# A change to a kernel

A Trainium2 kernel in raw Bass. Each change is traced through the code before it is run; then its result is given, and at the end why.

## The inputs

From the reference program:

~~~python
D_MODEL = 1024
BATCH = 1
SEQ = 256
DEPTH = 2
GRID_W = 64
MEM_LEN = 256
HEAD_DIM = 64
Q_BLOCK = 128
ROPE_THETA = 10000.0
LN_EPS = 1e-5
RMS_EPS = 1e-6
NA_HEADS = 4
NA_ROWS = 8
NA_COLS = 16
GQA_HEADS = 8
GQA_KV_HEADS = 2
GQA_GROUP = GQA_HEADS // GQA_KV_HEADS
MLA_HEADS = 4
MLA_Q_RANK = 256
MLA_KV_RANK = 128
MLA_NOPE = 64
MLA_ROPE = 32
MLA_V = 64
N_BRANCH = 3
A_WIDTH = NA_HEADS * HEAD_DIM
B_WIDTH = GQA_HEADS * HEAD_DIM
C_WIDTH = MLA_HEADS * MLA_V
IN_SPLITS = (A_WIDTH, A_WIDTH, A_WIDTH,
             B_WIDTH, GQA_KV_HEADS * HEAD_DIM, GQA_KV_HEADS * HEAD_DIM,
             MLA_Q_RANK, MLA_KV_RANK, MLA_ROPE,
             N_BRANCH * D_MODEL)
IN_COLS = sum(IN_SPLITS)
MEM_HEADS = 4
MEM_HEAD_DIM = D_MODEL // MEM_HEADS
D_FF = ((8 * D_MODEL // 3 + 127) // 128) * 128
N_EXPERTS = 8
TOP_K = 2
N_DENSE = (DEPTH + 1) // 2
N_MOE = DEPTH // 2
ALPHA = (2 * DEPTH) ** 0.25
BETA = (8 * DEPTH) ** -0.25
ATT_HEADS = D_MODEL // HEAD_DIM
MAX_REACH = 2048
def setup_inputs(seed=0):
    out = dict(first_inputs(seed))
    for name, value in second_inputs(seed + 1).items():
        if name != "x":
            out[name + "_2"] = value
    return out
def setup_inputs(seed=0):
    import zlib
    import numpy as np
    out = dict(_drawn_inputs(seed))
    spreads = {}
    factors = {'na_rpb': 2.83,
     'gqa_q_norm': 8.0,
     'gqa_k_norm': 8.0,
     'mla_q_norm': 4.377,
     'mla_kv_norm': 3.814,
     'ssm_a_re_2': 200.0,
     'ssm_glu_b_2': 8.0,
     'ssm_a_im_2': 30.76,
     'ssm_log_dt_2': 34.648,
     'ssm_b_re_2': 42.792,
     'ssm_b_im_2': 42.856,
     'ssm_c_re_2': 43.44,
     'ssm_c_im_2': 42.568}
    for name, (base, spread) in spreads.items():
        noise = np.random.default_rng([zlib.crc32(name.encode()), seed]).standard_normal(out[name].shape)
        drawn = base * np.exp(spread * noise) if base else spread * noise
        out[name] = jnp.asarray(drawn.astype(out[name].dtype))
    for name, factor in factors.items():
        out[name] = (out[name] * factor).astype(out[name].dtype)
    return out
~~~

## The kernel

This version passes the check below. Parts that the changes do not touch are left out, as marked.

~~~python
import itertools
from contextlib import ExitStack, contextmanager
import numpy as np
import concourse.bass as bass
from concourse import mybir
ALU = mybir.AluOpType
ACT = mybir.ActivationFunctionType
F32 = mybir.dt.float32
U32 = mybir.dt.uint32
AX = mybir.AxisListType
P = 128
T = 256
NT = T // P
D = 1024
KD = D // P
DEPTH = 2
GRID_W = 64
# ... lines 18 to 21 left out
NA_HEADS, NA_COLS = 4, 16
# ... lines 23 to 25 left out
MEM_HEADS, MEM_HD = 4, 256
D_FF = ((8 * D // 3 + 127) // 128) * 128
KF = D_FF // P
N_EXPERTS = 8
ALPHA = (2 * DEPTH) ** 0.25
# ... lines 31 to 33 left out
Z_WIDTHS = [512, 512, 416, 512] + [512] * 6
# ... lines 35 to 43 left out
EVEN_IN, EVEN_OUT = 5120, 1536
# ... lines 45 to 52 left out
SLOT = 4096
NSLOT = 5
HID_CHUNKS = D_FF // 256
# ... lines 56 to 58 left out
SHARED = GROUP - 1
FEW = PASSES * QUAD
SLOTS = PASSES * P
FEW_DOWN = [4, 4, 4, 4, 4, 2]
# ... lines 63 to 83 left out
        self.eng, self.sems = eng, sems
# ... lines 85 to 89 left out
    def at(self, name, count):
        return self.sems(name), self.value(name, count)
    def next(self, name, k=1):
        self.seen[name] = self.seen.get(name, 0) + k
        return self.at(name, self.seen[name])
    def passed(self, name, k=1):
        self.seen[name] = self.seen.get(name, 0) + k
    @contextmanager
    def loop(self, n, per):
        before = dict(self.seen)
# ... lines 100 to 110 left out
    def __init__(self, name, n, views, filled="banks_filled", uses=0):
        self.name, self.n, self.views, self.filled = name, n, views, filled
        self.next, self.uses = 0, [uses] * n
        self.order = list(range(n))
    def emptied(self, b):
        return f"{self.name}{b}_emptied"
def program(nc, d, out, stop=None):
    ctx = ExitStack()
    with ctx:
# ... lines 120 to 122 left out
        def sems(name):
            if name not in sem_table:
                sem_table[name] = ctx.enter_context(nc.semaphore(name))
            return sem_table[name]
        weights = sb("weights", [P, NSLOT, SLOT])
        h = sb("h", [P, NT, D])
        hT = sb("hT", [P, KD, T])
        big_flat = sb("big", [P, NT * EVEN_IN])
        att = sb("att", [P, 6144])
        prob = sb("prob", [P, 2, NT, T])
        probT = sb("probT", [P, 2, NT, T])
# ... lines 134 to 164 left out
        yT = att[:, 4096:6144].rearrange("p (k t) -> p k t", t=T)
# ... lines 166 to 176 left out
        wide = big_flat[:, :].rearrange("p (t n) -> p t n", t=NT)
        ident = const[:, C_ID:C_ID + P]
        hidT = big_flat[:, 0:KF * T].rearrange("p (k t) -> p k t", t=T)
# ... lines 180 to 186 stand in the diff
                  for j in range(5)]
        d_sums.append([big_flat[:, KF * T + 3072 + 512 * i:KF * T + 3584 + 512 * i].rearrange("p (r n) -> p r n", n=512)
# ... lines 189 to 193 left out
        d_kept = [prob[:, i, :, :].rearrange("p t n -> p (t n)") for i in range(2)]
# ... lines 195 to 202 left out
        hT_flat = hT[:, :, :].rearrange("p k t -> p (k t)")
# ... lines 204 to 208 left out
        hv = headT.rearrange("p (n t) -> p n t", t=T)
# ... lines 210 to 229 left out
        e_gT = att[:, 0:2048].rearrange("p (k t) -> p k t", t=T)
        e_attT = att[:, 2048:4096].rearrange("p (k t) -> p k t", t=T)
        e_yT = att[:, 4096:5120].rearrange("p (k t) -> p k t", t=T)
# ... lines 233 to 239 stand in the diff
             probT[:, :, :, :].rearrange("p b t n -> p (b t n)")))]
# ... lines 241 to 247 stand in the diff
            return (0, P) if t == 0 else (P, P + T)
        def table(col, n):
            return const[:, col:col + NT * n].rearrange("p (t n) -> p t n", t=NT)
        pair_mem = [ctx.enter_context(nc.psum_tensor(f"pair{i}", [P, NT, 512], F32)) for i in range(2)]
        bank_mem = [ctx.enter_context(nc.psum_tensor(f"bank{i}", [P, 512], F32)) for i in range(4)]
        pairs = Banks("pair", 2, pair_mem)
        banks = Banks("bank", 4, bank_mem)
        all_pairs = Banks("all_pair", 2, pair_mem, "all_filled", 1)
        all_banks = Banks("all_bank", 4, bank_mem, "all_filled", 1)
# ... lines 257 to 263 stand in the diff
        def on(stage):
            return STAGES.index(stage) < n_stages
        PER_EXPERT = {"all_filled": HID_CHUNKS * 2 + 2, "all_pair0_emptied": 7, "all_pair1_emptied": 6,
# ... lines 267 to 277 left out
        def _(pe):
# ... lines 279 to 282 left out
            slot_owed = [None]
            filling = [None]
            def mm(o, lhsT, rhs, **flags):
                ins = pe.matmul(o, lhsT, rhs, **flags)
                if slot_owed[0] is not None:
                    ins.then_inc(sems(slot_owed[0]), 1)
                    slot_owed[0] = None
                return ins
            def mm_t(o, src, identity):
                return mm(o, src, identity, is_transpose=True, start=True, stop=True)
            def begin(ring, name, late=False, b=None):
                if b is None:
                    b = ring.order[ring.next % len(ring.order)]
                    ring.next += 1
                if ring.uses[b]:
                    pe.wait_ge(*L.at(ring.emptied(b), ring.uses[b]))
                ring.uses[b] += 1
                if not late:
                    filled[ring.filled] += 1
                jobs[name] = (ring, b, filled[ring.filled], ring.uses[b])
                return ring.views[b]
            def end_late(ins, name):
                ring, b, _, use = jobs[name]
                filled["banks_filled"] += 1
                jobs[name] = (ring, b, filled["banks_filled"], use)
                end(ins)
            def end(ins, ring=banks):
                ins.then_inc(sems(ring.filled), 1)
            def emptied(name):
                ring, b, _, use = jobs[name]
                return L.at(ring.emptied(b), use)
            def transpose_rows(name, src, k_tiles):
                for j in range(0, k_tiles, 2):
                    o = begin(banks, (name, j))
                    n = min(2, k_tiles - j)
                    for i in range(n):
                        for t in range(NT):
                            ins = mm_t(o[:, (i * NT + t) * P:(i * NT + t + 1) * P], src(t, j + i), ident)
                    end(ins)
# ... lines 322 to 329 left out
            def next_tile():
                n = tiles_used[0]
                tiles_used[0] += 1
                s = n % NSLOT
                pe.wait_ge(*L.at(f"slot{s}_landed", 16 * (n // NSLOT + 1 + after_few[s])))
                return s
# ... lines 336 to 389 left out
            def product_rows(name, lhsT, ready=None):
                tiles = []
                for t in range(NT):
                    o = begin(pairs, (name, t), late=True)
                    for c in range(2):
                        jobs[name, t, c] = jobs[name, t]
                        if t == 0:
                            tiles.append(next_tile())
                        s = tiles[c]
                        for k in range(KD):
                            if ready and (t, c) == (0, 0) and k % 2 == 0:
                                pe.wait_ge(*L.next(ready))
                            ins = mm(o[:, c, :], lhsT(k, t), weights[:, s, k * 512:(k + 1) * 512],
                                     start=(k == 0), stop=(k == KD - 1))
                        end_late(ins, (name, t, c))
                        if t == 1:
                            slot_owed[0] = f"slot{s}_used"
# ... lines 407 to 423 left out
            def product_T(name, rhs, nk, b=None):
                s = next_tile()
                o = begin(pairs, name, b=b)
                for i in range(4):
                    for k in range(nk):
                        at = k * 512 + i * P
                        ins = mm(o[:, i // 2, i % 2 * T:(i % 2 + 1) * T], weights[:, s, at:at + P], rhs(k),
                                 start=(k == 0), stop=(k == nk - 1))
                end(ins)
                slot_owed[0] = f"slot{s}_used"
# ... lines 434 to 556 left out
            def mixer(l):
# ... lines 558 to 624 left out
                for i in range(PAIRS + 2):
# ... lines 626 to 654 left out
                    if i >= 2:
                        branch, m = branches[i - 2]
                        pe.wait_ge(*emptied((name, "probT", i - 2)))
# ... lines 658 to 678 left out
            def cross(l):
                memory = big_flat[:, 0:2048].rearrange("p (t n) -> p t n", t=NT)
                memT = big_flat[:, 2048:4096].rearrange("p (k t) -> p k t", t=T)
                pe.wait_ge(*L.next("mem_landed", 16))
# ... lines 683 to 708 stand in the diff
                for t in range(NT):
                    pe.wait_ge(*L.next("normed"))
                    rows_T(tname, t, h_at)
                    for c in range(2):
# ... lines 713 to 716 left out
                        for i in range(2):
                            for part in range(2):
                                for k in range(KD):
# ... lines 720 to 722 left out
                                    ins = mm(outs[c][:, i, part * T + t * P:part * T + (t + 1) * P],
                                             weights[:, s, at:at + P], hT_at(k, t), start=(k == 0), stop=(k == KD - 1))
                        if t == 1:
                            end_late(ins, (name, "up", c))
                            slot_owed[0] = f"slot{s}_used"
# ... lines 728 to 734 stand in the diff
                regions = {"Y": o[:, 0, 0:256], "Z": o[:, 1, 0:256], "W": w[:, 0:256], "V": v[:, 0:256]}
                tile = weights[:, s, :].rearrange("p (k n) -> p k n", n=512)
                t1, t2, t4 = bufs
                def one(label, region, tokens, block, start):
# ... lines 739 to 745 left out
                    else:
                        for i in range(2):
                            for k in range(KD // 2):
                                ins = mm(out[:, i * P:(i + 1) * P], block[:, k, i * P:(i + 1) * P], tokens(k),
                                         start=(start and (i, k) == (0, 0)),
# ... lines 751 to 758 stand in the diff
                    pe.wait_ge(*L.next("token_sums_ready"))
                one(5, "Z", total(0), t1, True)
                one(4, "V", half(1, 1), t4, True)
# ... lines 762 to 767 left out
                jobs[name] = jobs[name + (7,)]
# ... lines 769 to 784 stand in the diff
                    k = 2 * (sum(FEW_DOWN[:j]) // 2 + r)
                    a11, a12, a21, a22 = [hidT[:, k + x, t * P:(t + 1) * P] for t in range(NT) for x in range(2)]
                    s1, s2, s3, s4 = [d_tokens[j][:, x, r, :] for x in range(4)]
                    t1, t2, t4 = [t[:, r, :] for t in d_sums[j]]
                    tokens, block = {1: (a11, v[:, r, 0, 0:512]), 2: (a12, v[:, r, 1, 0:512]), 3: (s4, v[:, r, 1, 512:1024]),
# ... lines 790 to 802 left out
                for i in (1, 2, 6, 5, 3, 7, 4):
                    for j, r in rest:
                        if i == 1 and r == 0:
                            slots.append(next_tile())
                        if i == 6 and r == 0:
                            pe.wait_ge(*L.next("down_sums_ready"))
# ... lines 809 to 815 stand in the diff
                    if c < HID_CHUNKS:
# ... lines 817 to 832 left out
                pe.wait_ge(*emptied((name, "hidT", HID_CHUNKS - 1)))
                pe.wait_ge(*emptied((name, "hidT", HID_CHUNKS - 2)))
                outs = [begin(all_pairs, (name, "down", i)) for i in range(2)]
                k0 = 0
                for g, nk in enumerate(DOWN_GROUPS):
# ... lines 838 to 846 left out
                    ins.then_inc(sems(f"all{s}_used"), 1)
                    k0 += nk
                pe.wait_ge(*L.at(f"all{s}_used", (all_tiles[0] - 1) // NSLOT + 2))
                pe.sem_inc(sems("all_filled"), 1)
# ... lines 851 to 939 left out
                            def part(k):
                                at = (k0 + k) * SLOTS + q * P
                                return few_hidT[:, at:at + P]
# ... lines 943 to 1015 left out
                    pe.sem_inc(sems("banks_filled"), IN_FEW["banks_filled"])
# ... lines 1017 to 1042 left out
            def even():
# ... lines 1044 to 1190 left out
                for t in range(NT):
                    o = begin(pairs, ("eo", t), late=True)
                    for part, (src, nk) in enumerate(((e_yT, 4), (e_attT, KD))):
                        for c in range(2):
# ... lines 1195 to 1208 left out
                            elif t == 1:
                                ins.then_inc(sems(f"slot{s}_used"), 1)
            def odd():
# ... lines 1212 to 1232 left out
                for c in range(2):
                    banks_of = [begin(pairs, ("do", c), late=True), None, begin(banks, ("do", c, "third"), late=True),
                                begin(banks, ("do", c, "last"), late=True)]
                    first, second, third, last = banks_of[0][:, 0, :], banks_of[0][:, 1, :], banks_of[2], banks_of[3]
                    outs = {1: first[:, 0:256], 2: first[:, 256:512], 6: second[:, 0:256], 5: second[:, 256:512],
# ... lines 1238 to 1241 left out
                    def one(i, half):
                        tile = weights[:, slots[half], :].rearrange("p (k n) -> p k n", n=512)
                        t1, t2, t4 = do_tile_sums[half]
# ... lines 1245 to 1251 stand in the diff
                            ins = mm(outs[i], tokens, block, start=(i in (1, 6, 3, 7) and half == 0 and k == 0),
                                     stop=(half == 1 and k == 3), skip_group_check=True)
# ... lines 1254 to 1266 left out
                    else:
                        for i in (1, 2, 6, 5, 3, 7, 4):
                            for half in range(2):
# ... lines 1270 to 1274 left out
                                if i == 4 and half == 0:
                                    ins.then_inc(sems(f"slot{slots[half]}_used"), 1)
# ... lines 1277 to 1289 left out
            def filled(name):
                return L.at(jobs[name][0].filled, jobs[name][2])
            def bank(name):
                ring, b, _, _ = jobs[name]
                return ring.views[b], sems(ring.emptied(b))
            def emptied(name):
                ring, b, _, use = jobs[name]
                return L.at(ring.emptied(b), use)
# ... lines 1298 to 1301 left out
        def _(ve):
# ... lines 1303 to 1305 left out
            def link(ins):
                ins.then_inc(sems("vector_step"), 1)
                ve.wait_ge(*L.next("vector_step"))
            def copy(name, dst, src=lambda o: o[:, :, :]):
                ve.wait_ge(*filled(name))
                o, free = bank(name)
                ve.tensor_copy(dst, src(o)).then_inc(free, 1)
            def copies(name, dst, k_tiles):
                for j in range(0, k_tiles, 2):
                    n = min(2, k_tiles - j)
                    copy((name, j), dst[:, j:j + n, :],
                         lambda o: o[:, 0:n * T].rearrange("p (k t) -> p k t", t=T))
# ... lines 1318 to 1330 left out
            def norm_slot():
                s = norms[0] % 2
                norms[0] += 1
                if norms[0] == 1:
                    ve.wait_ge(*L.next("first_norm_landed", 16))
                else:
                    ve.wait_ge(*L.next(f"norm_par{s}_landed", 16))
                return norm_par[:, s, 0, :], norm_par[:, s, 1, :]
# ... lines 1339 to 1351 left out
            def row_norm(t, g, b):
                link(ve.bn_aggr(mv[:, t, :], stats[:, t, :, :]))
                begin_root(rstd[:, t, 0:1], LN_EPS, src=mv[:, t, 1:2])
                link(ve.scalar_tensor_tensor(h[:, t, :], h[:, t, :], mv[:, t, 0:1], g, ALU.subtract, ALU.mult))
                finish_root(rstd[:, t, 0:1])
                ve.scalar_tensor_tensor(h[:, t, :], h[:, t, :], rstd[:, t, 0:1], b, ALU.mult, ALU.add)\
                  .then_inc(sems("normed"), 1)
                L.passed("normed")
# ... lines 1360 to 1437 left out
            def mixer(l):
# ... lines 1439 to 1527 left out
                for i in range(PAIRS + 2):
                    if i < PAIRS:
# ... lines 1530 to 1532 left out
                        if i < PAIRS_A:
                            for hh in range(2):
                                ve.wait_ge(*L.next(f"bias{hh}_landed", 16))
# ... lines 1536 to 1557 left out
                    if i >= 2:
                        copy((name, "value", i - 2), yT[:, i - 2, :], lambda o: o[:, 0:T])
                merges((name, PAIRS + 2))
# ... lines 1561 to 1576 stand in the diff
                ve.tensor_copy(logit[:, :, :], o[:, 0, 0:NT * 8].rearrange("p (t n) -> p t n", t=NT)).then_inc(free, 1)
                ve.wait_ge(*emptied(("router", 1)))
# ... lines 1579 to 1683 left out
            def moe(row):
# ... lines 1685 to 1695 left out
                with ve.If(largest > FEW):
                    for ring in (all_pairs, all_banks):
                        for i in range(ring.n):
                            ve.sem_inc(sems(ring.emptied(i)), 1)
                    with L.loop(N_EXPERTS, PER_EXPERT) as ex:
                        ffn_body(("ffn", 1), bass.ds(ex, 1))
                    for i in range(2):
                        ring, b, _, _ = jobs[("ffn", 1), "down", i]
                        ve.wait_ge(*L.at(ring.emptied(b), ring.uses[b]))
                    row(0)
                    for name, n in IN_FEW.items():
                        if name != "banks_filled":
                            ve.sem_inc(sems(name), n)
                    for name, n in FEW_STEPS.items():
                        ve.sem_inc(sems(name), n)
# ... lines 1711 to 1721 left out
            def ffn_body(name, col):
# ... lines 1723 to 1732 left out
                for i in range(2):
                    ve.wait_ge(*filled((name, "down", i)))
                    o, free = bank((name, "down", i))
                    for t in range(NT):
                        hc = h[:, t, 512 * i:512 * i + 512]
                        ins = ve.scalar_tensor_tensor(hc, o[:, t, :], gate[:, t, col], hc, ALU.mult, ALU.add)
# ... lines 1739 to 1745 stand in the diff
                return ve.tensor_tensor(s4, a12, s2, ALU.subtract)
            def sums_of_tile(at, bufs, done="sums_ready"):
                s, landed = at
                ve.wait_ge(*L.at(f"slot{s}_landed", 16 * landed))
                tile = weights[:, s, :].rearrange("p (k n) -> p k n", n=512)
                b11, b12 = tile[:, 0:4, 0:256], tile[:, 0:4, 256:512]
                b21, b22 = tile[:, 4:8, 0:256], tile[:, 4:8, 256:512]
                t1, t2, t4 = bufs
                link(ve.tensor_tensor(t1, b12, b11, ALU.subtract))
                ve.tensor_tensor(b12, b22, b12, ALU.subtract)
                link(ve.tensor_tensor(t2, b22, t1, ALU.subtract))
                ve.tensor_tensor(t4, b21, t2, ALU.subtract).then_inc(sems(done), 1)
                ve.wait_ge(*L.next(done))
            def crossed_tile(name, kept, dest, ahead=lambda: None):
# ... lines 1760 to 1762 left out
                p1, p5, p4, p6 = [kept[:, i, :] for i in range(4)]
                def add(t, c, a, b):
                    d = dest(t, c)
                    if len(d.shape) == 3:
                        a, b = [v.rearrange("p (i n) -> p i n", n=P) for v in (a, b)]
                    return ve.tensor_tensor(d, a, b, ALU.add)
# ... lines 1769 to 1809 left out
            def sums_of_down(j):
                s, landed = ffn_tile(HID_CHUNKS + j)
                ve.wait_ge(*L.at(f"slot{s}_landed", 16 * landed))
                half, k = FEW_DOWN[j] // 2, sum(FEW_DOWN[:j])
                tile = weights[:, s, 0:1024 * FEW_DOWN[j]].rearrange("p (r k n) -> p r k n", k=2, n=1024)
                b11, b12 = tile[:, :, 0, 0:512], tile[:, :, 0, 512:1024]
                b21, b22 = tile[:, :, 1, 0:512], tile[:, :, 1, 512:1024]
                t1, t2, t4 = d_sums[j]
                a = hidT[:, k:k + 2 * half, :].rearrange("p (r x) t -> p r x t", x=2)
                a11, a12, a21, a22 = [a[:, :, x, t * P:(t + 1) * P] for t in range(NT) for x in range(2)]
                s1, s2, s3, s4 = [d_tokens[j][:, i, :, :] for i in range(4)]
# ... lines 1821 to 1827 left out
                ve.tensor_tensor(t4, b21, t2, ALU.subtract).then_inc(sems("down_sums_ready"), 1)
                L.passed("down_sums_ready")
            def dense_ffn(name):
                ve.wait_ge(*emptied((("hT", "ffn", 0), 1, 1)))
                sums_of_tile(ffn_tile(2), tile_sums[0])
                sums_of_tokens(hT, token_sums).then_inc(sems("token_sums_ready"), 1)
# ... lines 1834 to 1844 left out
                for j in range(2, 5):
                    ve.wait_ge(*L.next("down_tiles_done"))
# ... lines 1847 to 1890 stand in the diff
                    ve.wait_ge(*filled((("hT", "ffn", l), 1, 1)))
                    link(ve.tensor_scalar(h[:, :, :], h[:, :, :], ALPHA, None, ALU.mult))
                    dense_ffn(("ffn", 0))
# ... lines 1894 to 1905 left out
            def even():
                ssm()
                attention()
                g_att, _ = norm_slot()
                g_odd, _ = norm_slot()
# ... lines 1911 to 2085 left out
                def ahead(c):
                    if c < 8:
                        sums_of_tile(odd_tile(c), odd_tile_sums[c % 2])
                ve.wait_ge(*emptied((("dT",), 1, 1)))
                ahead(2)
                sums_of_tokens(hT, odd_sums).then_inc(sems("token_sums_ready"), 1)
# ... lines 2092 to 2178 left out
        def _(act):
# ... lines 2180 to 2209 left out
            def copies(name, dst, k_tiles):
                for j in k_tiles:
                    act.wait_ge(*filled((name, j)))
                    o, free = bank((name, j))
                    at = j - k_tiles[0]
                    act.activation(dst[:, at:at + 2, :], o[:, :].rearrange("p (k t) -> p k t", t=T), ACT.Copy)\
                       .then_inc(free, 1)
# ... lines 2217 to 2222 left out
            def row_copies(name, t):
                for j in range(2):
                    act.wait_ge(*filled((name, t, j)))
                    o, free = bank((name, t, j))
                    act.activation(hT[:, 4 * j:4 * j + 4, t * P:(t + 1) * P],
                                   o[:, :].rearrange("p (k t) -> p k t", t=P), ACT.Copy).then_inc(free, 1)
            def rows(name, roots=1):
                for t in range(NT):
                    for _ in range(roots):
                        row_root(t)
                    row_copies(name, t)
            def ffn_body(name):
                for c in range(HID_CHUNKS):
                    act.wait_ge(*filled((name, "up", c)))
                    o, _ = bank((name, "up", c))
                    act.activation(silu[:, c % 2, :, :], o[:, :, 0:256], ACT.Silu).then_inc(sems("silu_done"), 1)
            def crossed_chunk(name, c):
                o, _ = bank((name, "up", c))
                def keep(i, label, region, done):
                    act.wait_ge(*filled((name, "up", c, label)))
                    act.activation(kept[:, i, :], region, ACT.Copy).then_inc(sems(done), 1)
                def gate(t, ready):
                    act.wait_ge(*ready)
# ... lines 2246 to 2251 left out
                act.wait_ge(*filled((name, "up", c, 4)))
                v, v_free = bank((name, "up", c, 4))
# ... lines 2254 to 2259 stand in the diff
                    act.wait_ge(*filled(name + (label,)))
                    act.activation(kept[:, i, :], region, ACT.Copy).then_inc(sems(done), 1)
                keep(0, 1, o[:, 0, 0:256], "first_kept")
                keep(1, 5, o[:, 1, 0:256], "fifth_kept")
                act.wait_ge(*filled(name + (4,)))
                v, v_free = bank(name + (4,))
                act.activation(kept[:, 2, :], v[:, 0:256], ACT.Copy).then_inc(v_free, 1)
                keep(3, 6, o[:, 0, 0:256], "sixth_kept")
            def dense_ffn(name):
                for c in range(2):
                    act.wait_ge(*filled((name, "up", c)))
                    o, _ = bank((name, "up", c))
# ... lines 2272 to 2274 left out
            def mixer(l):
                name = ("m", l)
                def evac(job, dst, func=ACT.Copy, view=lambda o: o[:, :]):
                    act.wait_ge(*filled(job))
                    o, free = bank(job)
                    act.activation(dst, view(o), func).then_inc(free, 1)
# ... lines 2281 to 2301 left out
                for i in range(PAIRS + 1):
                    if i < PAIRS:
# ... lines 2304 to 2308 left out
                        for hh in range(2):
                            for t in range(NT):
# ... lines 2311 to 2314 left out
                                else:
                                    ins = act.activation(p, ring.views[b][:, hh, t * T:(t + 1) * T], ACT.Exp, bias=low,
                                                         scale=scales[i], accum_out=total)
                        ins.then_inc(sems("exp_done") if i < PAIRS_A else sems(ring.emptied(b)), 1)
                    gates_out((name, i))
                    if i:
                        act.wait_ge(*filled((name, "probT", i - 1)))
# ... lines 2322 to 2324 left out
                        act.activation(m_probT, o.rearrange("p h (j n) -> p h j n", j=NT), ACT.Copy).then_inc(free, 1)
                    if i == 3:
                        evac(("qpeT", l), hv[:, H_QPE, :], view=lambda o: o[:, 0:T])
            def ssm_params():
# ... lines 2329 to 2336 left out
                act.activation(cs, x, ACT.Sin, scale=TURN).then_inc(sems("ssm_lam"), 1)
            rows(("hT", "mix", 0))
            for l in range(DEPTH):
                if on(f"mix{l}"):
                    mixer(l)
                    row_root(0)
                    if on(f"mem{l}"):
# ... lines 2344 to 2357 stand in the diff
                        act.wait_ge(*L.next("top_gap"))
                        act.activation(rstd[:, :, 1], rstd[:, :, 0], ACT.Exp).then_inc(sems("second_exp"), 1)
# ... lines 2360 to 2364 left out
                        with act.Else():
                            for g in range(N_GROUPS):
                                for c in range(HID_CHUNKS):
                                    for q in range(PASSES):
                                        act.wait_ge(*filled(("few_up", g, c, q)))
                                        o, _ = bank(("few_up", g, c, q))
                                        act.activation(few_silu[:, (PASSES * c + q) % 4, :], o[:, 0:256], ACT.Silu)\
                                           .then_inc(sems("few_silu_done"), 1)
            if on("even"):
# ... lines 2374 to 2393 left out
                def evacuated(name, dst, func=ACT.Copy):
                    act.wait_ge(*filled(name))
                    o, free = bank(name)
                    act.activation(dst, o[:, :], func).then_inc(free, 1)
# ... lines 2398 to 2509 left out
                                 d["mem"].rearrange("(t p) n -> p t n", p=P)).then_inc(sems("mem_landed"), 16)
# ... lines 2511 to 2665 left out
    out, at = np.empty((P, k // P * n), w.dtype), 0
# ... lines 2667 to 2676 left out
    rows = T // GRID_W
    r, c = np.arange(T) // GRID_W, np.arange(T) % GRID_W
    first = np.clip(c - NA_COLS // 2, 0, GRID_W - NA_COLS)
# ... lines 2680 to 2695 left out
    for at, rot in ((C_COSB, HD), (C_COSC, ROPE_C)):
# ... lines 2697 to 2770 left out
    par = [a["ssm_a_re_2"][0], a["ssm_a_im_2"][0], np.repeat(a["ssm_log_dt_2"][0][:, None], 64, axis=1)]
# ... lines 2772 to 2795 left out
~~~

## The check

Each version is built for the chip and then run in the instruction-level simulator with its race detector on. The run must end, and the outputs must be finite and agree with the reference within bounds. A version can fail by a data race, a semaphore race, a deadlock, NaN or inf, wrong values, a read of memory that it has not written, or a refusal by the build. The simulator fills memory that was never written with NaN and refuses most reads of bytes that still belong to an earlier tile.

## Change 1, to the kernel above

~~~diff
--- before.py
+++ after.py
@@ -180,7 +180,10 @@
         hid = big_flat[:, KF * T:KF * T + 1024].rearrange("p (b t n) -> p b t n", b=2, t=NT)
         silu = att[:, 0:1024].rearrange("p (b t n) -> p b t n", b=2, t=NT)
         spare = (att[:, 1024:4096], att[:, 4096:6144], big_flat[:, KF * T + 2048:KF * T + 3072])
-        token_sums = big_flat[:, KF * T:KF * T + 2048].rearrange("p (i k t) -> p i k t", i=4, t=P)
+        def quarters(flat):
+            v = flat.rearrange("p (i k t) -> p i k t", i=4, t=P)
+            return [v[:, i, :, :] for i in range(4)]
+        token_sums = quarters(big_flat[:, KF * T:KF * T + 2048])
         tile_sums = [[spare[0][:, 1024 * i:1024 * i + 1024].rearrange("p (k n) -> p k n", n=256) for i in range(3)],
                      [v.rearrange("p (k n) -> p k n", n=256) for v in (spare[1][:, 0:1024], spare[1][:, 1024:2048], spare[2])]]
         d_sums = [[t.rearrange("p k n -> p (k n)").rearrange("p (r n) -> p r n", n=512) for t in tile_sums[(j + 1) % 2]]
@@ -233,7 +236,14 @@
         e_sig = att[:, 5120:6144].rearrange("p (k t) -> p k t", t=T)
         window = att[:, 4096:6144].rearrange("p (g s t) -> p g s t", g=4, s=NT)
         odd_T = big_flat[:, 4096:8192].rearrange("p (k t) -> p k t", t=T)
-        odd_sums = att[:, 0:2048].rearrange("p (i k t) -> p i k t", i=4, t=P)
+        mem_sums_flat = [buf.rearrange("p b t n -> p (b t n)") for buf in (prob, probT)]
+        mem_sums = [[flat.rearrange("p (x k t) -> p x k t", x=2, t=P)[:, x, :, :] for flat in mem_sums_flat for x in range(2)]][0]
+        mem_tile_sums = [[big_flat[:, 4096 + 3072 * b + 1024 * i:5120 + 3072 * b + 1024 * i].rearrange("p (k n) -> p k n", n=256)
+                          for i in range(3)] for b in range(2)]
+        mem_kept = att[:, 4096:5120].rearrange("p (i n) -> p i n", n=256)
+        xo_sums = [big_flat[:, 4096 + 2048 * i:6144 + 2048 * i].rearrange("p (r n) -> p r n", n=512) for i in range(3)]
+        xo_tokens = hT_flat.rearrange("p (i r t) -> p i r t", i=4, t=P)
+        odd_sums = quarters(att[:, 0:2048])
         odd_tile_sums = [[v.rearrange("p (k n) -> p k n", n=256) for v in vs] for vs in (
             (att[:, 2048:3072], att[:, 3072:4096], big_flat[:, 8192:9216]),
             (big_flat[:, 9216:10240], prob[:, :, :, :].rearrange("p b t n -> p (b t n)"),
@@ -241,7 +251,7 @@
         do_tile_sums = [[v.rearrange("p (k n) -> p k n", n=256) for v in
                          (att[:, 4096:5120], att[:, 5120:6144], big_flat[:, 8192:9216])], odd_tile_sums[1]]
         odd_kept = bias[:, :, :, :].rearrange("p b t n -> p (b t) n")
-        do_sums = [v.rearrange("p (i k t) -> p i k t", i=4, t=P) for v in (hT_flat, big_flat[:, 2048:4096])]
+        do_sums = [quarters(v) for v in (hT_flat, big_flat[:, 2048:4096])]
         y_out = big_flat[:, 0:2048].rearrange("p (t n) -> p t n", t=NT)
         ssm_v = [ssm_s[:, i, :] for i in range(16)]
         def e_queries(t):
@@ -257,7 +267,8 @@
         jobs, tiles_used = {}, [0]
         ended_in = {}
         block = ctx.enter_context(nc.Block())
-        first_ffn_tile = len(Z_WIDTHS) + 2 + 3 + 2 + 4 + 4
+        first_mem_tile = len(Z_WIDTHS) + 2 + 3 + 2
+        first_ffn_tile = first_mem_tile + 4 + 4
         first_odd_tile = first_ffn_tile + HID_CHUNKS + len(FEW_DOWN) + len(Z_WIDTHS) + 2 + 3 + 2 + 4 + 4 + 8 + 1 + 2 + 2 + 2
         STAGES = ["emb", "mix0", "mem0", "ffn0", "mix1", "mem1", "ffn1", "even", "odd"]
         n_stages = len(STAGES) if stop is None else STAGES.index(stop) + 1
@@ -683,26 +694,31 @@
                 transpose_rows(("memT", l), lambda t, kk: memory[:, t, kk * P:(kk + 1) * P], KD)
                 pe.wait_ge(*emptied((("memT", l), KD - 2)))
                 memT_at = lambda kk, t: memT[:, kk, t * P:(t + 1) * P]
-                for c in range(2):
-                    product_T(("kT", l, c), lambda kk: memT[:, kk, :], KD)
-                product(("v0", l), memT_at, KD, [512], KD)
+                product_T(("kT", l, 0), lambda kk: memT[:, kk, :], KD)
+                def memT_half(j, t):
+                    return lambda k: memT_at(KD // 2 * j + k, t)
+                seven_products(("kT", l, 1), memT_half, mem_sums, mem_tile_sums[1], first=True)
+                seven_products(("v0", l), memT_half, mem_sums, mem_tile_sums[0], by_token=True)
                 pe.wait_ge(*L.next("normed", 2))
-                transpose_rows(("hT", "mem", l), lambda t, kk: h[:, t, kk * P:(kk + 1) * P], KD)
-                pe.wait_ge(*emptied((("hT", "mem", l), KD - 2)))
-                for c in range(2):
-                    product_T(("qT", l, c), lambda kk: hT[:, kk, :], KD)
-                pe.wait_ge(*emptied(("qT", l, 1)))
+                transpose_rows(("hT", "mem", l), h_at, KD)
+                pe.wait_ge(*emptied((("hT", "mem", l), 2)))
+                seven_products(("qT", l, 0), hT_half, mem_sums, mem_tile_sums[1], first=True,
+                               second=lambda: pe.wait_ge(*emptied((("hT", "mem", l), KD - 2))))
+                seven_products(("qT", l, 1), hT_half, mem_sums, mem_tile_sums[0])
                 last_v = product_in_steps(("v", l), memT_at, KD, [512], 2)
                 def values(i):
                     def v(j):
+                        if (i, j) == (0, 0):
+                            pe.wait_ge(*emptied(("v0", l)))
                         if (i, j) == (MEM_HEADS // 2, 0):
                             pe.wait_ge(*emptied((("v", l), 0)))
                         return memory[:, j, i * MEM_HD:(i + 1) * MEM_HD]
                     return v
                 heads(("x", l), [([(hv[:, 2 * i + j, :], hv[:, 8 + 2 * i + j, :]) for j in range(2)],
-                                  values(i), MEM_HD, False) for i in range(MEM_HEADS)], last_v)
+                                  values(i), MEM_HD, False) for i in range(MEM_HEADS)], last_v,
+                      before=lambda i: pe.wait_ge(*emptied(("qT", l, i // 2))) if i in (0, 2) else None)
                 pe.wait_ge(*emptied((("x", l), "value", 3)))
-                product_rows(("xo", l), yT_at)
+                seven_rows(("xo", l), yT_at, xo_sums, xo_tokens, "xo_sums_ready")
             def dense_ffn(name, tname):
                 assert tiles_used[0] == first_ffn_tile
                 outs, tiles = [], []
@@ -728,7 +744,7 @@
                 for c in range(2, HID_CHUNKS):
                     seven_products((name, "up", c), hT_half, token_sums, tile_sums[c % 2], first=(c == 2))
                 dense_down(name)
-            def seven_products(name, half, sums, bufs, by_token=False, first=False):
+            def seven_products(name, half, sums, bufs, by_token=False, first=False, second=lambda: None):
                 s = next_tile()
                 o = begin(pairs, name, late=True)
                 w, v = begin(banks, name + (2,), late=True), begin(banks, name + (4,), late=True)
@@ -751,8 +767,9 @@
                                          stop=(k == KD // 2 - 1), skip_group_check=True)
                     end_late(ins, name + (label,))
                 def total(i):
-                    return lambda k: sums[:, i, k, :]
+                    return lambda k: sums[i][:, k, :]
                 one(1, "Y", half(0, 0), tile[:, 0:4, 0:256], True)
+                second()
                 one(2, "W", half(1, 0), tile[:, 4:8, 0:256], True)
                 pe.wait_ge(*L.next("sums_ready"))
                 if first:
@@ -769,16 +786,37 @@
                 slot_owed[0] = f"slot{s}_used"
             def hT_half(j, t):
                 return lambda k: hT_at(KD // 2 * j + k, t)
+            def rows_accumulators(name):
+                first, second = begin(pairs, (name, "A"), late=True), begin(pairs, (name, "B"), late=True)
+                outs = {1: first[:, 0, :], 2: first[:, 1, :], 5: second[:, 0, :], 3: second[:, 1, :]}
+                for i in (1, 2):
+                    jobs[name, i] = jobs[name, "A"]
+                for i in (5, 3):
+                    jobs[name, i] = jobs[name, "B"]
+                for i in (6, 7, 4):
+                    outs[i] = begin(banks, (name, i), late=True)[:, :]
+                return outs
+            def seven_rows(name, rows, sums, tokens_of, ready):
+                outs = rows_accumulators(name)
+                left, right = next_tile(), next_tile()
+                lt, rt = [weights[:, s, :].rearrange("p (r k n) -> p r k n", k=2, n=512) for s in (left, right)]
+                for i in (1, 2, 6, 5, 3, 7, 4):
+                    if i == 6:
+                        pe.wait_ge(*L.next(ready))
+                    for r in range(4):
+                        a11, a12, a21, a22 = [rows(2 * r + x, t) for t in range(NT) for x in range(2)]
+                        s1, s2, s3, s4 = [tokens_of[:, x, r, :] for x in range(4)]
+                        t1, t2, t4 = [t[:, r, :] for t in sums]
+                        tokens, block = {1: (a11, lt[:, r, 0, :]), 2: (a12, lt[:, r, 1, :]), 3: (s4, rt[:, r, 1, :]),
+                                         4: (a22, t4), 5: (s1, t1), 6: (s2, t2), 7: (s3, rt[:, r, 0, :])}[i]
+                        ins = mm(outs[i], tokens, block, start=(r == 0), stop=(r == 3))
+                    end_late(ins, (name, i))
+                    if i == 2:
+                        slot_owed[0] = f"slot{left}_used"
+                slot_owed[0] = f"slot{right}_used"
             def dense_down(name):
                 pe.wait_ge(*emptied((name, "up", HID_CHUNKS - 2)))
-                first, second = begin(pairs, (name, "down", "A"), late=True), begin(pairs, (name, "down", "B"), late=True)
-                outs = {1: first[:, 0, :], 2: first[:, 1, :], 5: second[:, 0, :], 3: second[:, 1, :]}
-                for i in (1, 2):
-                    jobs[name, "down", i] = jobs[name, "down", "A"]
-                for i in (5, 3):
-                    jobs[name, "down", i] = jobs[name, "down", "B"]
-                for i in (6, 7, 4):
-                    outs[i] = begin(banks, (name, "down", i), late=True)[:, :]
+                outs = rows_accumulators((name, "down"))
                 slots = []
                 def one(i, j, r):
                     v = weights[:, slots[j], 0:1024 * FEW_DOWN[j]].rearrange("p (r k n) -> p r k n", k=2, n=1024)
@@ -809,7 +847,7 @@
                         ins = one(i, j, r)
                         if i == 4 and r == FEW_DOWN[j] // 2 - 1 and j < len(FEW_DOWN) - 1:
                             ins.then_inc(sems(f"slot{slots[j]}_used"), 1)
-                    end_late(ins, (name, "down", i))
+                    end_late(ins, ((name, "down"), i))
                 slot_owed[0] = f"slot{slots[-1]}_used"
             def ffn_body(name):
                 for c in range(HID_CHUNKS + 1):
@@ -1245,7 +1283,7 @@
                         for k in range(4):
                             k1, k2 = 8 * half + k, 8 * half + 4 + k
                             a11, a12, a22 = odd_T[:, k1, 0:P], odd_T[:, k2, 0:P], odd_T[:, k2, P:T]
-                            s1, s2, s3, s4 = [do_sums[half][:, x, k, :] for x in range(4)]
+                            s1, s2, s3, s4 = [do_sums[half][x][:, k, :] for x in range(4)]
                             tokens, block = {1: (a11, tile[:, k, 0:256]), 2: (a12, tile[:, 4 + k, 0:256]),
                                              3: (s4, tile[:, 4 + k, 256:512]), 4: (a22, t4[:, k, :]),
                                              5: (s1, t1[:, k, :]), 6: (s2, t2[:, k, :]), 7: (s3, tile[:, k, 256:512])}[i]
@@ -1561,16 +1599,56 @@
                 residual_norm(("o", l))
             def cross(l):
                 memory = big_flat[:, 0:2048].rearrange("p (t n) -> p t n", t=NT)
-                for c in range(2):
-                    copy(("kT", l, c), hv[:, 8 + 4 * c:12 + 4 * c, :].rearrange("p (a b) t -> p a (b t)", a=2))
-                copy((("v0", l), 0), memory[:, :, 0:512])
-                copies(("hT", "mem", l), hT, KD)
-                for c in range(2):
-                    copy(("qT", l, c), hv[:, 4 * c:4 * c + 4, :].rearrange("p (a b) t -> p a (b t)", a=2))
+                copy(("kT", l, 0), hv[:, 8:12, :].rearrange("p (a b) t -> p a (b t)", a=2))
+                base = (first_ffn_tile + HID_CHUNKS + len(FEW_DOWN) if l else 0) + first_mem_tile
+                def tile(i):
+                    return (base + i) % NSLOT, (base + i) // NSLOT + 1
+                def summed(src):
+                    sums_of_tokens(src, mem_sums).then_inc(sems("token_sums_ready"), 1)
+                    L.passed("token_sums_ready")
+                def ahead(i):
+                    return lambda: sums_of_tile(tile(i), mem_tile_sums[i % 2])
+                memT = big_flat[:, 2048:4096].rearrange("p (k t) -> p k t", t=T)
+                ve.wait_ge(*emptied((("memT", l), KD - 2)))
+                ahead(1)()
+                summed(memT)
+                crossed_tile(("kT", l, 1), mem_kept, lambda t, i: hv[:, 12 + 2 * i:14 + 2 * i, t * P:(t + 1) * P], ahead(2))
+                crossed_tile(("v0", l), mem_kept, lambda t, i: memory[:, t, 256 * i:256 * i + 256], ahead(3))
+                ve.wait_ge(*emptied((("hT", "mem", l), KD - 2)))
+                summed(hT)
+                crossed_tile(("qT", l, 0), mem_kept, lambda t, i: hv[:, 2 * i:2 * i + 2, t * P:(t + 1) * P], ahead(4))
+                crossed_tile(("qT", l, 1), mem_kept, lambda t, i: hv[:, 4 + 2 * i:6 + 2 * i, t * P:(t + 1) * P])
+                (ls, ln), (rs, rn) = tile(6), tile(7)
+                lt, rt = [weights[:, s, :].rearrange("p (r k n) -> p r k n", k=2, n=512) for s in (ls, rs)]
+                t1, t2, t4 = xo_sums
+                def weight_sums(i):
+                    if i == 0:
+                        ve.wait_ge(*L.at(f"slot{ls}_landed", 16 * ln))
+                        ve.wait_ge(*L.at(f"slot{rs}_landed", 16 * rn))
+                    for r in (slice(0, 2), slice(2, 4)):
+                        b11, b12, b21, b22 = lt[:, r, 0, :], rt[:, r, 0, :], lt[:, r, 1, :], rt[:, r, 1, :]
+                        o, a, b = ((t1[:, r, :], b12, b11), (b12, b22, b12), (t2[:, r, :], b22, t1[:, r, :]),
+                                   (t4[:, r, :], b21, t2[:, r, :]))[i]
+                        link(ve.tensor_tensor(o, a, b, ALU.subtract))
+                def behind(i):
+                    if i < 4:
+                        weight_sums(i)
+                def token_sums_of(m):
+                    a11, a12, a21, a22 = [yT[:, 2 * m + x, t * P:(t + 1) * P] for t in range(NT) for x in range(2)]
+                    s1, s2, s3, s4 = [xo_tokens[:, i, m, :] for i in range(4)]
+                    link(ve.tensor_tensor(s1, a21, a22, ALU.add))
+                    link(ve.tensor_tensor(s2, s1, a11, ALU.subtract))
+                    ve.tensor_tensor(s3, a11, a21, ALU.subtract)
+                    return ve.tensor_tensor(s4, a12, s2, ALU.subtract)
                 def store(name, m):
                     copy(name, yT[:, 2 * m:2 * m + 2, :], lambda o: o[:, :].rearrange("p (k t) -> p k t", t=T))
-                heads(("x", l), MEM_HEADS, store, MEM_HD ** -0.5)
-                residual_norm(("xo", l))
+                    ve.wait_ge(*emptied(name))
+                    ins = token_sums_of(m)
+                    if m == MEM_HEADS - 1:
+                        ins.then_inc(sems("xo_sums_ready"), 1)
+                        L.passed("xo_sums_ready")
+                heads(("x", l), MEM_HEADS, store, MEM_HD ** -0.5, behind=behind)
+                rows_added(("xo", l), norm_slot(), ALPHA)
             def route():
                 ve.wait_ge(*filled(("router", 1)))
                 o, free = bank(("router", 1))
@@ -1739,7 +1817,7 @@
                     ins.then_inc(free, 1)
             def sums_of_tokens(src, dst):
                 a11, a12, a21, a22 = [src[:, 4 * j:4 * j + 4, t * P:(t + 1) * P] for t in range(NT) for j in range(2)]
-                s1, s2, s3, s4 = [dst[:, i, :, :] for i in range(4)]
+                s1, s2, s3, s4 = dst
                 link(ve.tensor_tensor(s1, a21, a22, ALU.add))
                 link(ve.tensor_tensor(s2, s1, a11, ALU.subtract))
                 ve.tensor_tensor(s3, a11, a21, ALU.subtract)
@@ -1847,44 +1925,45 @@
                     sums_of_down(j)
                 sums_of_down(5)
                 ssm_params()
-                g, b = norm_slot()
+                rows_added((name, "down"), norm_slot())
+            def rows_added(name, par, alpha=1.0):
                 def part(t, c):
                     return h[:, t, 512 * c:512 * c + 512]
-                def add(t, c, src, done=link):
-                    done(ve.tensor_tensor(part(t, c), part(t, c), src, ALU.add))
+                def add(t, c, src, done=link, scale=1.0):
+                    done(ve.scalar_tensor_tensor(part(t, c), part(t, c), scale, src, ALU.mult, ALU.add))
                 def freeing(i):
                     def done(ins):
-                        ins.then_inc(bank((name, "down", i))[1], 1)
-                        ve.wait_ge(*emptied((name, "down", i)))
+                        ins.then_inc(bank((name, i))[1], 1)
+                        ve.wait_ge(*emptied((name, i)))
                     return done
-                first, second = bank((name, "down", "A"))[0], bank((name, "down", "B"))[0]
-                p6, p7, p4 = [bank((name, "down", i))[0][:, :] for i in (6, 7, 4)]
+                first, second = bank((name, "A"))[0], bank((name, "B"))[0]
+                p6, p7, p4 = [bank((name, i))[0][:, :] for i in (6, 7, 4)]
                 x, k1 = d_kept
-                ve.wait_ge(*filled((name, "down", 2)))
-                add(0, 0, first[:, 0, :])
+                ve.wait_ge(*filled((name, 2)))
+                add(0, 0, first[:, 0, :], scale=alpha)
                 add(0, 0, first[:, 1, :])
                 ve.bn_stats(stats[:, 0, 0, :], part(0, 0))
-                ve.wait_ge(*L.next("down_kept"))
-                ve.sem_inc(bank((name, "down", "A"))[1], 1)
-                ve.wait_ge(*filled((name, "down", 6)))
+                ve.wait_ge(*L.next("rows_kept"))
+                ve.sem_inc(bank((name, "A"))[1], 1)
+                ve.wait_ge(*filled((name, 6)))
                 freeing(6)(ve.tensor_tensor(x, k1, p6, ALU.add))
-                add(0, 1, x)
-                ve.wait_ge(*filled((name, "down", 5)))
+                add(0, 1, x, scale=alpha)
+                ve.wait_ge(*filled((name, 5)))
                 add(0, 1, second[:, 0, :])
-                ve.wait_ge(*filled((name, "down", 3)))
+                ve.wait_ge(*filled((name, 3)))
                 add(0, 1, second[:, 1, :])
                 link(ve.bn_stats(stats[:, 0, 1, :], part(0, 1)))
-                row_norm(0, g, b)
-                add(1, 1, second[:, 0, :], freeing("B"))
-                ve.wait_ge(*filled((name, "down", 7)))
+                row_norm(0, *par)
+                add(1, 1, second[:, 0, :], freeing("B"), scale=alpha)
+                ve.wait_ge(*filled((name, 7)))
                 freeing(7)(ve.tensor_tensor(x, x, p7, ALU.add))
                 add(1, 1, x)
                 ve.bn_stats(stats[:, 1, 1, :], part(1, 1))
-                add(1, 0, x)
-                ve.wait_ge(*filled((name, "down", 4)))
+                add(1, 0, x, scale=alpha)
+                ve.wait_ge(*filled((name, 4)))
                 add(1, 0, p4, freeing(4))
                 link(ve.bn_stats(stats[:, 1, 0, :], part(1, 0)))
-                row_norm(1, g, b)
+                row_norm(1, *par)
                 rows_normed()
             def ffn(l):
                 if l == 0:
@@ -2254,6 +2333,10 @@
                 act.activation(kept[:, 2, :], v[:, 0:256], ACT.Copy).then_inc(v_free, 1)
                 keep(3, 6, o[:, 0, 0:256], "sixth_kept")
                 gate(1, L.next("gate_summed"))
+            def rows_kept(name):
+                act.wait_ge(*filled((name, 1)))
+                o, _ = bank((name, "A"))
+                act.activation(d_kept[1], o[:, 0, :], ACT.Copy).then_inc(sems("rows_kept"), 1)
             def kept_parts(name, kept):
                 o, _ = bank(name)
                 def keep(i, label, region, done):
@@ -2344,14 +2427,21 @@
                         copies(("memT", l), big_flat[:, 2048:4096].rearrange("p (k t) -> p k t", t=T), range(0, KD, 2))
                     row_root(1)
                 if on(f"mem{l}"):
+                    kept_parts(("kT", l, 1), mem_kept)
+                    act.wait_ge(*emptied(("kT", l, 1)))
+                    kept_parts(("v0", l), mem_kept)
+                    copies(("hT", "mem", l), hT, range(0, KD, 2))
+                    act.wait_ge(*emptied(("v0", l)))
+                    kept_parts(("qT", l, 0), mem_kept)
+                    act.wait_ge(*emptied(("qT", l, 0)))
+                    kept_parts(("qT", l, 1), mem_kept)
                     exps(("x", l), MEM_HEADS, MEM_HD ** -0.5, False)
+                    rows_kept(("xo", l))
                     rows(("hT", "ffn", l))
                 if on(f"ffn{l}"):
                     if l == 0:
                         dense_ffn(("ffn", l))
-                        act.wait_ge(*filled((("ffn", l), "down", 1)))
-                        o, _ = bank((("ffn", l), "down", "A"))
-                        act.activation(d_kept[1], o[:, 0, :], ACT.Copy).then_inc(sems("down_kept"), 1)
+                        rows_kept((("ffn", l), "down"))
                         ssm_params()
                         rows(("hT", "mix", 1))
                     else:
~~~

### Trace

1. Hunks in order.
 - `quarters` turns `token_sums`, `odd_sums` and `do_sums` into lists of four.
 - New views: `mem_sums` over `prob`/`probT`; `mem_tile_sums` and `xo_sums` over `big_flat` 4096:10240; `mem_kept` over `att` 4096:5120; `xo_tokens` over `hT`.
 - `first_mem_tile` is split out.
 - PE `cross`: kT1, v0, qT0 and qT1 become `seven_products`, xo becomes `seven_rows`, and waits move.
 - `seven_products` gains `second`; `total` indexes the list.
 - `rows_accumulators` is shared with `dense_down`, whose job keys become `((name, "down"), i)`.
 - Vector `cross`: tile and token sums, `crossed_tile`, `behind`, `store`, `rows_added`.
 - `rows_added` is split from `dense_ffn`, with an alpha; `down_kept` becomes `rows_kept`.
 - ACT: `rows_kept`, four `kept_parts`, and the hT copies.

2. List views. `total` reads `sums[i][:, k, :]`, `do_sums[half][x][:, k, :]` matches, and `s1, s2, s3, s4 = dst` unpacks four. For `mem_sums`, each flat buffer is 2·2·256 = 1024 = 2·4·128, giving two [P,4,128] views each, four in all. The `[[...]][0]` yields the flat list. Shapes agree.

3. Tile numbers. `first_mem_tile` = 10+2+3+2 = 17 and `first_ffn_tile` stays 25. D_FF is 2816, so HID_CHUNKS = 11 and FEW_DOWN has 6 entries; the l=1 base is 25+17+17 = 59. PE takes kT0 (0), kT1 (1), v0 (2), qT0 (3), qT1 (4), v (5), xo (6, 7). Vector asks for `ahead(1)` to `ahead(4)` and `tile(6), tile(7)`. For l=0 these are tiles 18..21, 23 and 24; 23 is slot 3, landing 5, equal to PE's `n // NSLOT + 1` with `after_few` zero before the MoE. Counts match.

4. Buffer parity. PE uses `mem_tile_sums[1]`, [0], [1], [0] for tiles 1, 2, 3, 4; vector writes `mem_tile_sums[i % 2]`. Could `ahead(3)` overwrite [1] while kT1 is read? It runs inside the crossing of v0, after the crossing of kT1 returned, which needed that tile's finished products. `ahead(4)` against v0 closes likewise. `sums_ready` has four increments and four PE waits per layer.

5. Token sums. `summed(memT)` waits for the memT copies, then writes `prob`/`probT`; kT1 waits `token_sums_ready` through `first=True`, and v0 reuses the sums. `summed(hT)` comes after `crossed_tile(("v0", l), ...)`, so v0's reads are over, and qT0 waits the second increment. Running PE totals are 2 after mem0, 3 after ffn0, 5 after mem1, 6 in odd; vector increments the same number. The heads later overwrite `prob` with exponentials, but ACT waits for scores that PE issues after qT1. The Trainium skill's TensorE page says matmuls start and complete in program order, so the sums have been read.

6. Partial hT wait. PE waits only for `("hT","mem",l), 2`, meaning ACT has copied j=0 and j=2, hT tiles 0..3. Product 1 reads `half(0, 0)`, k 0..3. `second()` then waits for KD-2 before `half(1, 0)`, and later products follow it. Closed.

7. Destinations. Without `by_token`, output is column tile i by 128 tokens. kT1 goes to `hv[:, 12 + 2 * i:14 + 2 * i, t half]`, a 3-D dest, which `add` handles by splitting (i n). The old copy put kT1 in hv 12:16, the same place. qT0 fills 0:4, qT1 fills 4:8. v0 by token fills `memory[:, t, 256 * i:...]`, columns 0:512. The raw memory rows were transposed before that.

8. Kept parts. ACT writes `mem_kept` (yT's first half) after PE has left the o product. Reuse is guarded by `act.wait_ge(*emptied(("kT", l, 1)))`, then by v0 and qT0. Is the pair freed by the crossing's last read? Those lines are left out. The wiring is at least consistent: `jobs[name] = jobs[name + (7,)]` ties the name to the last product, which the final sums need.

9. Lost waits. The removed `emptied(("qT", l, 1))` covered hv and v0. New cover: `before` waits qT0 at i=0 and qT1 at i=2, and `values` waits v0 at (0,0). Heads 0 and 1 use hv 0..3, heads 2 and 3 use 4..7. The K half was written earlier on vector than qT0's completion. How `heads` uses `before` and `behind` is left out.

10. Progress. Four banks: kT1 takes two, v0 two, the four hT transposes reuse all. ACT order is kept kT1, wait, kept v0, copies, wait v0. Vector's v0 crossing needs only ACT's earlier kept v0, so W is freed and the transposes proceed. No cycle appears.

11. xo weights. `lt` holds B11 and B21 as `[:, r, 0]` and `[:, r, 1]`, `rt` holds B12 and B22, since each old tile held eight k by 512 columns. Steps: t1 = b12−b11; b12 := b22−b12; t2 = b22−t1; t4 = b21−t2, each linked. Products: 1 = a11·b11, 2 = a12·b21, 3 = s4·b22, 4 = a22·t4, 5 = s1·t1, 6 = s2·t2, 7 = s3·(changed b12). PE touches changed data only after `xo_sums_ready`, waited at i=6. The left slot's release rides on product 6's first matmul, also after that wait, so the refill cannot overtake vector's reads of `lt`.

12. Could the signal precede t4? It follows the fourth store; the guard `if i < 4` suits a loop that runs past the heads, so weight step 3 plausibly comes first. The call site is not printed.

13. Aliases. `xo_sums` overlaps `mem_tile_sums[0]`, but qT1's crossing precedes the heads on vector. `xo_tokens` overwrites hT only in the stores, after qT1. `store` waits its own copy before reading yT. PE waits the fourth value before yT.

14. `rows_added`: (0,0) = αh+p1+p2; (0,1) = αh+p1+p6+p5+p3; (1,1) = αh+p5+(p1+p6+p7); (1,0) = αh+(p1+p6+p7)+p4. This is the correct product, alpha once per part; the dense path keeps 1.0 after its prescale. Each instruction has one PSUM tensor input, as the skill's PSUM page requires.

15. ACT and vector may both read the bank of product 1, in `rows_kept` and in `add(0, 0, first[:, 0, :])`. The PSUM page counts simultaneous reads as collisions on the chip. The same two accesses, with the same waits, stood in the dense path of the version that passed this simulator, so the detector accepts the pair; the new call adds only another instance.

16. ACT's row 0 copies need PE transposes after `normed`, in the unused fourth bank and 6's bank, freed before row norm 0. The row 1 root follows. `dense_ffn` then needs pair A (freed early) and B (freed in the (1,1) add). hT is rewritten only after product 4, by PE order. Closed.

17. No fault is established. The riskiest access is the in-place b12 and `xo_sums` read by product 6 onward, closed by `pe.wait_ge(*L.next(ready))`. Unseen call sites leave some doubt. The forecast is a pass.

Verdict before the run: it passes the check (chance of passing: 73 in 100).

### Result

The version failed with a data race.

~~~text
PsumBankConflict: PSUM bank conflict (core 0): DVE READ(pair0) and the earlier Activation READ(pair0) both use PSUM bank 0, partitions 0-31, and nothing orders them: the earlier instruction is Activation instruction #113 and engine DVE is only synchronized with Activation instructions through #112.
Prior Instruction I-11735 : ACT Activation wait:S[banks_filled]>=121 out=[dt.float32@prob_set+512:[[1024, 128], [1, 512]]] in=[dt.float32@pair0_set:[[1024, 128], [1, 512]], 0, 1, 0] func=ActivationFunctionType.Copy  update:S[rows_kept]++1
Current Instruction I-9132 : DVE TensorScalarPtr wait:S[banks_filled]>=122 out=[dt.float32@h_set:[[2048, 128], [1, 512]]] in=[dt.float32@h_set:[[2048, 128], [1, 512]], 1.4142135623730951, dt.float32@pair0_set:[[1024, 128], [1, 512]]] op0=AluOpType.mult reverse0=False op1=AluOpType.add reverse1=False apply_transpose=False is_tensor_scalar_addr=False is_scalar_tensor_tensor=True is_tensor_tensor_scan=False negate_second_output=False  update:S[vector_step]++1
~~~

## Trying a fix

The message names two reads of pair0 bank 0: Activation instruction #113, the Copy in `rows_kept`, waits for `banks_filled` 121, and the DVE add with scalar 1.4142135623730951 waits for 122. DVE is synchronized with Activation only through #112. Step 15 names this pair but clears it from the dense path, where `ssm_params()` on both engines likely orders the copy before the adds. The new call `rows_added(("xo", l), norm_slot(), ALPHA)` has nothing between. Its wait for product 2 orders PE only, and `L.next("rows_kept")` comes after both adds. The repair can put the copy's completion before `add(0, 0, first[:, 0, :], scale=alpha)`. Moving that wait inside the shared `rows_added` serves both callers, and pair A is still released after the adds.

~~~diff
--- before.py
+++ after.py
@@ -1941,8 +1941,8 @@
                 x, k1 = d_kept
                 ve.wait_ge(*filled((name, 2)))
+                ve.wait_ge(*L.next("rows_kept"))
                 add(0, 0, first[:, 0, :], scale=alpha)
                 add(0, 0, first[:, 1, :])
                 ve.bn_stats(stats[:, 0, 0, :], part(0, 0))
-                ve.wait_ge(*L.next("rows_kept"))
                 ve.sem_inc(bank((name, "A"))[1], 1)
                 ve.wait_ge(*filled((name, 6)))
~~~

The copy increments `rows_kept` on completion, so DVE starts its first read of bank 0 only afterwards. The copy waits only for product 1, which PE ends without needing these adds, so no cycle arises. The number of waits and increments is unchanged. The remaining risk is a later fault hidden by this stop, in the four crossed tiles of layer 1 or in the row products, whose helpers are partly left out. Chance of passing: 80 in 100.

The patched version passed the check.

The run confirms that with the wait moved the check finds no further fault; the patched version was not run on a chip. This cures the fault. Of the vector instructions that now wait for ACT's copy, only the first add reads its bank. The second add reads bank 1 of the pair and `bn_stats` reads `h`, so these two did not need the wait. The same line also covers the dense call, whose earlier protection through `ssm_params()` is a guess at left-out lines, as the try says with "likely". The printed lines show no other place to mend.

## Why change 1 failed

The Trainium skill's PSUM page has two engines collide on one bank and quadrant when their accesses overlap in time, reads against reads included, so such a pair must be ordered by a wait, direct or through a chain of waits. Here the copy waits for product 1 and the add for product 2, and neither wait puts the add after the copy. Before the change `cross` used `product_rows` and `residual_norm`, and ACT made no such copy there. On a chip an overlap raises `PSUM_COLLISION` and can return wrong data.

The trace in hindsight. Step 15 went wrong. It found the exact pair and cited the collision rule, then closed it with "so the detector accepts the pair; the new call adds only another instance." It assumed without checking that nothing else ordered the pair in the dense path.

The printed diff shows a difference: `ssm_params()` stands directly before `rows_added((name, "down"), norm_slot())` on vector, and after `rows_kept((("ffn", l), "down"))` on ACT. `cross` has nothing of the kind between `heads` and its own call.

Step 17's "No fault is established" fell with it. The tile counts recount correctly: 17, 25, 59, and tile 23 in slot 3 at landing 5. The patched version passed, so the run showed no second fault.

To carry over. When an epilogue is factored out and called from a second place, check at that new call that every two accesses by different engines to one PSUM bank and quadrant, reads included, are ordered by a wait or a chain of waits from the end of one to the start of the other. Two reads that each wait only for matmuls are not ordered with each other unless a chain of waits runs from the end of one to the start of the other, and the old call may owe its safety to neighbouring instructions.
